# A change to a kernel

A Trainium2 kernel in raw Bass. Each change is traced through the code before it is run; then its result is given, and at the end why.

## The inputs

From the reference program:

~~~python
D_MODEL = 2048
BATCH = 1
SEQ = 1024
DEPTH = 1
CHUNK = 64
LEFT_CHUNKS = 8
N_BAND = LEFT_CHUNKS + 1
HEAD_DIM = 128
D_MIX = D_MODEL
D_A = D_MIX // 2
D_B = D_MIX - D_A
H_A = D_A // HEAD_DIM
H_B = D_B // HEAD_DIM
REL_CLIP = 128
H_IDX = 8
D_IDX = 64
TOPK_MAX = 256
Q_BLOCK = 128
D_PLE = 256
ROPE_THETA = 10000.0
LN_EPS = 1e-5
NEG = -1e30
ALPHA = (2.0 * DEPTH) ** 0.25
BETA = (8.0 * DEPTH) ** -0.25
SPLIT_SIZES = (D_A, D_A, D_A, D_A, D_B, HEAD_DIM, HEAD_DIM, D_B, H_IDX * D_IDX, D_IDX, H_IDX)
V_PARTS = (2, 6)
D_IN = sum(SPLIT_SIZES)
SPLIT_IDX = tuple(int(v) for v in np.cumsum(SPLIT_SIZES)[:-1])
kernel_name = 'hybrid_chunk_relpos_dsa_deepnorm'
_drawn_inputs = setup_inputs
def setup_inputs(seed: int = 0) -> dict:
    key = jax.random.key(seed)
    ks = jax.random.split(key, 14)
    f32 = jnp.float32
    x = jax.random.normal(ks[0], (BATCH, SEQ, D_MODEL), f32)
    p = jax.random.normal(ks[1], (DEPTH, BATCH, SEQ, D_PLE), f32)
    start = jax.random.randint(ks[2], (BATCH, 1), 0, 4096, dtype=jnp.int32)
    positions = start + jnp.arange(SEQ, dtype=jnp.int32)[None, :]
    col_scale = jnp.concatenate([jnp.full((n,), BETA if i in V_PARTS else 1.0, f32)
                                 for i, n in enumerate(SPLIT_SIZES)])
    w_in = jax.random.normal(ks[3], (DEPTH, D_MODEL, D_IN), f32) * (D_MODEL ** -0.5) * col_scale
    b_in = 0.01 * jax.random.normal(ks[4], (DEPTH, D_IN), f32)
    rel_bias = 0.2 * jax.random.normal(ks[5], (DEPTH, H_A, 2 * REL_CLIP + 1), f32)
    w_out = jax.random.normal(ks[6], (DEPTH, D_MIX, D_MODEL), f32) * (D_MIX ** -0.5) * BETA
    w_ple = jax.random.normal(ks[7], (DEPTH, D_PLE, D_MODEL), f32) * (D_PLE ** -0.5) * BETA
    w_ple_gate = jax.random.normal(ks[8], (DEPTH, D_MODEL, D_MODEL), f32) * (D_MODEL ** -0.5)
    b_ple_gate = 0.01 * jax.random.normal(ks[9], (DEPTH, D_MODEL), f32)
    ln_g = 1.0 + 0.02 * jax.random.normal(ks[10], (DEPTH, D_MODEL), f32)
    ln_b = 0.01 * jax.random.normal(ks[11], (DEPTH, D_MODEL), f32)
    return {'x': x, 'p': p, 'positions': positions, 'w_in': w_in, 'b_in': b_in, 'rel_bias': rel_bias,
            'w_out': w_out, 'w_ple': w_ple, 'w_ple_gate': w_ple_gate, 'b_ple_gate': b_ple_gate,
            'ln_g': ln_g, 'ln_b': ln_b}
def setup_inputs(seed=0):
    import zlib
    import numpy as np
    out = dict(_drawn_inputs(seed))
    spreads = {}
    factors = {'b_in': 8.0,
     'rel_bias': 8.0,
     'w_out': 3.039,
     'b_ple_gate': 54.87,
     'ln_g': 8.197,
     'ln_b': 16.649}
    for name, (base, spread) in spreads.items():
        noise = np.random.default_rng([zlib.crc32(name.encode()), seed]).standard_normal(out[name].shape)
        drawn = base * np.exp(spread * noise) if base else spread * noise
        out[name] = __import__('jax').numpy.asarray(drawn.astype(out[name].dtype))
    for name, factor in factors.items():
        out[name] = (out[name] * factor).astype(out[name].dtype)
    return out
~~~

## The kernel

This version passes the check below. Parts that the changes do not touch are left out, as marked.

~~~python
from contextlib import ExitStack
import numpy as np
import concourse.bass as bass
from concourse import mybir
F32 = mybir.dt.float32
F32R = mybir.dt.float32r
BF16 = mybir.dt.bfloat16
I32 = mybir.dt.int32
ALU = mybir.AluOpType
ACT = mybir.ActivationFunctionType
P = 128
SEQ = 1024
D_MODEL = 2048
D_IN = 6984
D_PLE = 256
CHUNK = 64
HEAD_DIM = 128
H_A = 8
H_B = 8
H_IDX = 8
D_IDX = 64
TOPK = 256
# ... lines 23 to 27 left out
NEG = -1e30
TAKEN = -3e38
KT = D_MODEL // P
ST = SEQ // P
HALF = SEQ // 2
COL = 512
BIAS_COLS = D_IN // P
COL_QA, COL_KA, COL_VA, COL_GA, COL_QB, COL_KB, COL_VB, COL_GB, COL_QI = 0, 8, 16, 24, 32, 40, 41, 42, 50
COL_KW = BIAS_COLS * P
KW = D_IDX + H_IDX
FIRST_PICKED = TOPK // P
BAND_TILES = 5
MASK_AT = [P, 0] + [2 * P + sum((j + 1) * P for j in range(FIRST_PICKED, b)) for b in range(FIRST_PICKED, ST)]
MASK_COLS = MASK_AT[-1] + SEQ
SCORE_AT = [None, None] + [m - 2 * P for m in MASK_AT[2:]]
# ... lines 43 to 58 left out
class Chain:
    def __init__(self, eng, sem):
        self.eng, self.sem, self.n, self.base = eng, sem, 0, 0
    def step(self, ins):
        ins.then_inc(self.sem, 1)
        self.n += 1
    def wait(self):
        hold(self.eng, self.sem, self.base + self.n)
    def link(self, ins):
        self.step(ins)
        self.wait()
    def enter(self, i, per):
        self.start, self.per, self.base, self.n = self.base + self.n, per, self.base + self.n + i * per, 0
    def leave(self, count):
        assert self.n == self.per, self.n
        self.base, self.n = self.start + count * self.per, 0
def f(ap):
    return ap.bitcast(F32)
def matmul3(nc, out, l_hi, l_lo, r_hi, r_lo, start, stop, **kw):
    nc.tensor.matmul(out, l_hi, r_hi, start=start, stop=False, **kw)
    nc.tensor.matmul(out, l_hi, r_lo, start=False, stop=False, **kw)
    return nc.tensor.matmul(out, l_lo, r_hi, start=False, stop=stop, **kw)
def load_index_block(nc, sem, m, io):
    with ExitStack() as ctx:
        st = Store(nc, ctx)
        RAW, PART = 2, 4
        w_raw = st.sb("iw_raw", [P, RAW, 4, P])
        w_hi = st.sb("iw_hi", [P, PART, 4, P], F32R)
        w_lo = st.sb("iw_lo", [P, PART, 4, P], F32R)
# ... lines 88 to 93 left out
        with ExitStack() as rows:
            x_row = Store(nc, rows).sb("x_row", [P, 2, D_MODEL])
        qi_hi = st.sb("qi_hi", [P, SEQ], F32R)
        qi_lo = st.sb("qi_lo", [P, SEQ], F32R)
        plain = st.sb("i_plain", [P, 2, COL])
# ... lines 99 to 101 left out
        proj = [st.ps(f"i_proj{n}", [P, 2, COL]) for n in range(2)]
        dots = [st.ps(f"i_dots{n}", [P, 2, COL]) for n in range(2)]
        x_ps = [dots[g // 2][:, g % 2, :].rearrange("p (k q) -> p k q", k=4) for g in range(4)]
# ... lines 105 to 107 left out
        x_in = [sem("x_in0"), sem("x_in1")]
        small_in, b_turned, b_ok = sem("small_in"), sem("b_turned"), sem("b_ok")
        x_turned, x_hi_ok, x_free = sem("x_turned"), sem("x_hi_ok"), sem("x_free")
        tab_steps, rest_ok, tab_ok, head_tab_out = sem("tab_steps"), sem("rest_ok"), sem("tab_ok"), sem("head_tab_out")
        rel_in, rel_ok, rel_out = sem("rel_in"), sem("rel_ok"), sem("rel_out")
        raw_in = [sem("iw_in0"), sem("iw_in1")]
        hi_ok, lo_ok, chunk_used = sem("iw_hi_ok"), sem("iw_lo_ok"), sem("iw_used")
        plain_ok, rope_steps, roped, part_hi, part_lo = (
# ... lines 116 to 118 left out
        x_rows = io["x"].rearrange("(t p) d -> t p d", p=P)
        tables = [(0, m.sin_i, rest, 0.0), (0, m.cos_i, rest, 0.25), (1, rest, rest, 0.0), (1, pos, pos, 0.25)]
        TILES = 5
        cols = [(COL_KW, KW)] + [((COL_QI + t) * P, P) for t in range(4)]
        w_rows = io["w_in"].rearrange("(c k p) n -> c p k n", k=4, p=P)
        steps = [(t, hh, b) for t in range(4) for b in range(FIRST_PICKED, ST) for hh in range(2)]
        PER_TILE = len(steps) // 4
        STEP_K = KT - PER_TILE
        def parts(t, h):
            at = slice(h * COL, (h + 1) * COL)
            return (ki_hi[0:D_IDX, at], ki_lo[0:D_IDX, at]) if t == 0 else (qi_hi[:, at], qi_lo[:, at])
# ... lines 130 to 149 stand in the diff
                sp.wait_ge(rel_ok, 1)
                sp.dma_start(io["rel_pad"][:, 0:3 * P - 1], rel[:, 0:3 * P - 1]).then_inc(rel_out, 16)
                sp.wait_ge(rel_out, 16)
                pad = io["rel_pad"]
                sp.dma_start(io["rel_skew"], bass.AP(tensor=pad.tensor, offset=pad.offset + P - 1,
# ... lines 155 to 157 left out
            def _(pool):
                nc.gpsimd.memset(m.ident, 0.0).then_inc(ident_zero, 1)
                pool.wait_ge(ident_zero, 1)
                nc.gpsimd.affine_select(out=m.ident, in_=m.ident, compare_op=ALU.not_equal, fill=1.0, base=0,
                                        pattern=[[-1, P]], channel_multiplier=1).then_inc(ident_ok, 1)
                for k in range(4 * TILES):
                    n = cols[k // 4][1]
                    pool.wait_ge(hi_ok, k + 1)
                    nc.gpsimd.tensor_tensor(w_lo[:, k % PART, :, 0:n], w_raw[:, k % RAW, :, 0:n],
                                            f(w_hi[:, k % PART, :, 0:n]), ALU.subtract).then_inc(lo_ok, 1)
# ... lines 168 to 183 stand in the diff
                        pe.wait_ge(score_ok, n - 1)
                    if n % PER_TILE == 0:
                        pe.wait_ge(part_lo, 2 * t + 3)
                    if b == ST // 2 and hh == 0:
                        pe.wait_ge(part_lo, 2 * t + 4)
                    rows, at = slice(D_IDX * hh, D_IDX * hh + D_IDX), slice(b * P, b * P + P)
                    for c0 in range(0, (b + 1) * P, COL):
                        c1 = min(c0 + COL, (b + 1) * P)
                        last = matmul3(nc, dots[n % 2][:, c0 // COL, 0:c1 - c0], qi_hi[rows, at], qi_lo[rows, at],
                                       ki_hi[rows, c0:c1], ki_lo[rows, c0:c1], True, True)
# ... lines 194 to 200 stand in the diff
                        pe.wait_ge(b_ok, 1)
                    for k in range(KT):
                        c = 4 * t + k // 4
                        if t >= 2 and k >= STEP_K:
                            dot((t - 2) * PER_TILE + k - STEP_K)
# ... lines 206 to 214 stand in the diff
                        for h in range(2):
                            for j in range(4):
                                last = nc.tensor.transpose(w_ps[:, h, bass.ts(j, H_IDX)], plain[D_IDX:KW, h, bass.ts(j, P)],
                                                           m.ident[D_IDX:KW, D_IDX:KW])
                            last.then_inc(wi_turned, 1)
                        pe.wait_ge(ki_both, 32)
                        pe.wait_ge(wi_ok, 1)
# ... lines 222 to 224 left out
            def _(act):
                act.dma_start(pos_i, io["positions"].partition_broadcast(P)).then_inc(small_in, 16)
                act.dma_start(rotary[:], io["rotary"]).then_inc(small_in, 16)
                act.dma_start(b_row[:], io["b_in"][0:BIAS_COLS * P].rearrange("(t p) -> t p", p=P)).then_inc(small_in, 16)
# ... lines 229 to 240 stand in the diff
                    if k >= PART:
                        act.wait_ge(chunk_used, k - PART + 1)
                    nc.scalar.copy(w_hi[:, k % PART, :, 0:n], w_raw[:, k % RAW, :, 0:n]).then_inc(hi_ok, 1)
                def table(n):
                    _, out, arg, _ = tables[n]
                    act.wait_ge(rest_ok, n + 1)
                    nc.scalar.activation(out, arg, ACT.Sin).then_inc(tab_ok, 1)
                def relu(n):
                    _, _, b = steps[n]
                    w = (b + 1) * P
# ... lines 251 to 273 stand in the diff
                            act.wait_ge(wi_turned, h + 1)
                        elif t:
                            act.wait_ge(part_lo, 2 * t - 1 + h)
                        nc.scalar.activation(plain[0:n, h, :], proj[t % 2][0:n, h, :], ACT.Identity, bias=bias[0:n, :])
                        for q in range(n // 32):
                            o = q ^ 1
                            last = nc.scalar.activation(swapped[32 * q:32 * q + 32, h, :], proj[t % 2][32 * o:32 * o + 32, h, :],
                                                        ACT.Identity, bias=bias[32 * o:32 * o + 32, :])
                        last.then_inc(plain_ok, 1)
                    for h in range(2):
                        act.wait_ge(roped, 2 * t + h + 1)
                        if t >= 2 and h == 0:
# ... lines 286 to 296 stand in the diff
            def _(dve):
                dve.sem_inc(x_free, 4)
                with dve.Fori(0, ST // 2) as i:
                    for j in range(2):
                        s = i * 2 + j
                        for g in range(4):
                            dve.wait_ge(x_hi_ok, 4 * s + g + 1)
                            part = (slice(None), slice(4 * g, 4 * g + 4), bass.ds(s * P, P))
                            nc.vector.tensor_tensor(m.x_lo[part], x_ps[g], f(m.x_hi[part]), ALU.subtract).then_inc(x_free, 1)
# ... lines 306 to 308 left out
                dve.wait_ge(small_in, 64)
                tc.link(nc.vector.tensor_copy(pos, pos_i))
                def table(n):
                    width, _, arg, quarter = tables[n]
                    if quarter == 0.0:
                        tc.link(nc.vector.tensor_scalar(ang, pos, rotary[:, width:width + 1], None, ALU.mult))
                    tc.link(nc.vector.tensor_scalar(turns, ang, 1.0 / (2 * np.pi), quarter, ALU.mult, ALU.add))
                    tc.link(nc.vector.tensor_scalar(turns, turns, ROUND, -ROUND, ALU.add, ALU.add))
                    if n in (1, 2):
                        dve.wait_ge(tab_ok, n)
                    tc.link(nc.vector.scalar_tensor_tensor(arg, turns, -TWO_PI_1, ang, ALU.mult, ALU.add))
                    tc.link(nc.vector.scalar_tensor_tensor(arg, turns, -TWO_PI_2, arg, ALU.mult, ALU.add))
                    tc.link(nc.vector.scalar_tensor_tensor(arg, turns, -TWO_PI_3, arg, ALU.mult, ALU.add))
                    if quarter:
                        tc.link(nc.vector.tensor_scalar(arg, arg, 0.5 * np.pi, None, ALU.add))
                    else:
                        tc.link(nc.vector.tensor_scalar(arg, arg, rotary[:, 2 + width:3 + width], None, ALU.mult))
                    nc.vector.tensor_scalar(arg, arg, PI_BELOW, -PI_BELOW, ALU.min, ALU.max).then_inc(rest_ok, 1)
# ... lines 327 to 330 left out
                ch = Chain(dve, rope_steps)
                def score(n):
                    t, hh, b = steps[n]
                    head, w = 2 * t + hh, (b + 1) * P
                    at = m.scores[:, SCORE_AT[b]:SCORE_AT[b] + w]
                    d = dots[n % 2][:].rearrange("p a c -> p (a c)")[:, 0:w]
                    wi = w_idx[:, b, head:head + 1]
                    dve.wait_ge(relu_ok, n + 1)
                    if head == 0:
                        nc.vector.tensor_scalar(at, d, wi, None, ALU.mult).then_inc(score_ok, 1)
                        return
                    dve.wait_ge(score_ok, n if hh else n - PER_TILE + 2)
                    nc.vector.scalar_tensor_tensor(at, d, wi, at, ALU.mult, ALU.add).then_inc(score_ok, 1)
                for t in range(TILES):
                    r = D_IDX if t == 0 else P
                    for h in range(2):
                        at = slice(h * COL, (h + 1) * COL)
                        dve.wait_ge(plain_ok, 2 * t + h + 1)
                        if t == 0 and h == 0:
                            dve.wait_ge(tab_ok, 2)
# ... lines 351 to 357 stand in the diff
                    if t == 0:
                        table(2)
                        table(3)
                        dve.wait_ge(wi_turned, 2)
                        nc.vector.tensor_scalar(w_idx[:].rearrange("p (h j) n -> p h (j n)", h=2), w_ps[:, :, 0:4 * H_IDX],
                                                H_IDX ** -0.5, None, ALU.mult).then_inc(wi_ok, 1)
                        dve.wait_ge(wi_ok, 1)
                    if t == 1:
                        dve.wait_ge(head_tab_out, 32)
# ... lines 367 to 369 left out
                for b in range(FIRST_PICKED, ST):
                    end = SCORE_AT[b] + (b + 1) * P
                    dve.wait_ge(score_ok, 4 * PER_TILE)
                    nc.vector.memset(m.scores[0:CHUNK, end - CHUNK:end], NEG).then_inc(corner_ok, 1)
                dve.wait_ge(corner_ok, ST - FIRST_PICKED)
def gate_block(nc, sem, m, io):
    with ExitStack() as ctx:
        st = Store(nc, ctx)
        SLOTS = 3
        w_raw = st.sb("gw_raw", [P, SLOTS, COL])
        w_hi = st.sb("gw_hi", [P, SLOTS, COL], F32R)
        w_lo = st.sb("gw_lo", [P, SLOTS, COL], F32R)
# ... lines 382 to 384 left out
        p_row = term[:, 0:4, :].rearrange("p a (b c) -> p (a b) c", b=2)
        bias = st.sb("pg_bias", [P, COL])
        best = st.sb("best", [P, ST, 8])
        bank = [st.ps(f"g_bank{s}", [P, COL]) for s in range(ST)]
        NP, NG = D_PLE // P, KT
        CH = NP + NG
# ... lines 391 to 408 stand in the diff
                        rows = io["w_ple"][c * P:(c + 1) * P] if c < NP else io["w_pg"][(c - NP) * P:(c - NP + 1) * P]
                        sp.dma_start(w_raw[:, c % SLOTS, :], rows[:, bass.ds(i * COL, COL)]).then_inc(raw_in[c % SLOTS], 16)
                        if c == SLOTS:
                            sp.wait_ge(bank_free, (i + 1) * ST)
                            sp.dma_start(bias[:], io["b_pg"][bass.ds(i * COL, COL)].partition_broadcast(P)).then_inc(bias_in, 16)
            @block.gpsimd
            def _(pool):
                pool.sem_inc(lo_ok, SLOTS)
                with pool.Fori(0, BLOCKS) as i:
                    for c in range(CH):
                        pool.wait_ge(hi_ok, i * CH + c + 1)
                        nc.gpsimd.tensor_tensor(w_lo[:, c % SLOTS, :], w_raw[:, c % SLOTS, :], f(w_hi[:, c % SLOTS, :]),
# ... lines 421 to 428 stand in the diff
                pe.wait_ge(p_lo_ok, ST)
                with pe.Fori(0, BLOCKS) as i:
                    for c in range(CH):
                        pe.wait_ge(lo_ok, i * CH + c + 1 + SLOTS)
                        for s in range(ST):
                            at = bass.ts(s, P)
# ... lines 435 to 438 left out
                            if c < NP:
                                last = matmul3(nc, bank[s][:], pt_hi[:, c, at], pt_lo[:, c, at], w_hi[:, c % SLOTS, :],
                                               w_lo[:, c % SLOTS, :], c == 0, c == NP - 1)
                            else:
                                k = c - NP
                                last = matmul3(nc, bank[s][:], m.x_hi[:, k, at], m.x_lo[:, k, at], w_hi[:, c % SLOTS, :],
                                               w_lo[:, c % SLOTS, :], k == 0, k == NG - 1)
                            if c == NP - 1:
                                last.then_inc(ple_done, 1)
                            elif c == CH - 1:
                                last.then_inc(gate_done, 1)
                            elif s == ST - 1:
                                last.then_inc(chunk_used, 1)
            counted = [c for c in range(CH) if c not in (NP - 1, CH - 1)]
            @block.scalar
            def _(act):
                def split_hi(i, c):
                    c, i = c % CH, i + c // CH
                    act.wait_ge(raw_in[c % SLOTS], 16 * (i * (CH // SLOTS) + c // SLOTS + 1))
                    old = c - SLOTS
                    if old % CH == NP - 1:
                        act.wait_ge(ple_done, (i + old // CH + 1) * ST)
                    elif old % CH == CH - 1:
                        if not (isinstance(i, int) and i == 0):
                            act.wait_ge(gate_done, i * ST)
                    elif old >= 0 or not (isinstance(i, int) and i == 0):
                        before = (i + old // CH) * len(counted) + counted.index(old % CH) + 1
                        act.wait_ge(chunk_used, before)
                    nc.scalar.copy(w_hi[:, c % SLOTS, :], w_raw[:, c % SLOTS, :]).then_inc(hi_ok, 1)
                def column_block(i, last):
                    for c in range(CH):
                        if c + 2 < CH or not last:
                            split_hi(i, c + 2)
                        if c == NP - 1:
                            for s in range(ST):
                                if s % 2 == 0 and not (isinstance(i, int) and i == 0):
                                    act.wait_ge(term_out[s // 2], 16 * i)
                                act.wait_ge(ple_done, i * ST + s + 1)
                                nc.scalar.copy(term[:, s, :], bank[s][:]).then_inc(ple_ok, 1)
                    for s in range(ST + 1):
                        if s < ST:
                            act.wait_ge(biased, i * ST + s + 1)
                            nc.scalar.activation(bank[s][:], bank[s][:], ACT.Sigmoid).then_inc(sigmoid_ok, 1)
                        if s and s % 2 == 0:
                            act.wait_ge(bank_free, i * ST + ST + s)
                            act.dma_start(out_cols[:, s - 2:s, bass.ds(i * COL, COL)], term[:, s - 2:s, :]).then_inc(term_out[s // 2 - 1], 16)
                for s in range(ST):
                    act.wait_ge(p_turned, s + 1)
                    nc.scalar.copy(pt_hi[:, :, bass.ts(s, P)], bank[s][:, 0:NP * P].rearrange("p (k q) -> p k q", k=NP)) \
                        .then_inc(p_hi_ok, 1)
                split_hi(0, 0)
                split_hi(0, 1)
                column_block(0, False)
# ... lines 492 to 499 stand in the diff
                for s in range(ST):
                    dve.wait_ge(p_hi_ok, s + 1)
                    part = (slice(None), slice(None), bass.ts(s, P))
                    nc.vector.tensor_tensor(pt_lo[part], bank[s][:, 0:NP * P].rearrange("p (k q) -> p k q", k=NP),
                                            f(pt_hi[part]), ALU.subtract).then_inc(p_lo_ok, 1)
                ch = Chain(dve, pick_steps)
                def rounds(first, n):
                    group = [FIRST_PICKED + (first + j) % PICKED for j in range(n)]
                    for b in group:
                        at = m.scores[:, SCORE_AT[b]:SCORE_AT[b] + (b + 1) * P]
                        ch.step(nc.vector.max(best[:, b, :], at))
                    ch.wait()
                    for b in group:
                        at = m.scores[:, SCORE_AT[b]:SCORE_AT[b] + (b + 1) * P]
# ... lines 514 to 523 stand in the diff
                            dve.wait_ge(gate_done, i * ST + s + 1)
                            nc.vector.tensor_tensor(bank[s][:], bank[s][:], bias[:], ALU.add).then_inc(biased, 1)
                        if s:
# ... lines 527 to 539 stand in the diff
        self.head = head
        self.group = group
        self.chunk0 = chunk0
        self.raw0 = raw0
# ... lines 544 to 557 left out
def heads_block(nc, sem, m, io):
    with ExitStack() as ctx:
        st = Store(nc, ctx)
        SLOTS, LEAD, KC = 4, 3, 2
        PER = KT // KC
        w_raw = st.sb("hw_raw", [P, SLOTS, KC, P])
        w_hi = st.sb("hw_hi", [P, SLOTS, KC, P], F32R)
        w_lo = st.sb("hw_lo", [P, SLOTS, KC, P], F32R)
# ... lines 566 to 571 left out
        tab = st.sb("h_tab", [P, 2, SEQ])
# ... lines 573 to 579 left out
        proj = m.proj
# ... lines 581 to 585 left out
        raw_in = [sem(f"hw_in{n}") for n in range(SLOTS)]
        hi_ok, lo_ok, chunk_used = sem("hw_hi_ok"), sem("hw_lo_ok"), sem("hw_used")
# ... lines 588 to 592 left out
        y_out, toep_in, band_steps, band_ok, tab_in = sem("y_out"), sem("toep_in"), sem("band_steps"), sem("band_ok"), sem("h_tab_in")
# ... lines 594 to 602 left out
        A_TURN, B_TURN = 4 * PER, 2 * PER
# ... lines 604 to 613 left out
        def turn_b(j, last=False):
            tiles = [] if last else [("q", COL_QB + 1 + j, True), ("g", COL_GB + 1 + j, False)]
            c0 = (H_A + 1) * A_TURN
# ... lines 617 to 630 left out
        def blocks_before(t, b):
            return t.head * ST + b
# ... lines 633 to 635 left out
        def positions(t):
            return range(max(KT * len(t.tiles), ATTEND if t.head is not None else 0))
# ... lines 638 to 642 left out
            return any(r == role for r, _, _ in t.tiles)
        def ropes(t, role):
            return any(r == role and rot for r, _, rot in t.tiles)
        w_rows = io["w_in"].rearrange("(c k p) n -> c p k n", k=KC, p=P)
# ... lines 647 to 656 stand in the diff
                        if c == 4 and t.group == "A" and not ropes(t, "q"):
                            h = 0 if t.head is None else t.head + 1
                            wait(sp, band_ok, h)
                            sp.dma_start(toeplitz, io["rel_skew"][bass.ds(h, 1), :, :].rearrange("h p n -> p (h n)")) \
                                .then_inc(toep_in, 16)
                all_turns(sp, run)
                last = turn_b(H_B - 1, last=True)
                for k in range(KT):
                    if k < 2:
                        sp.wait_ge(lo_ok, last.chunk0 - 2 * (1 - k))
# ... lines 667 to 669 left out
                    if k < LAST:
                        if k < 2:
                            sp.wait_ge(part_lo, last.parts0)
# ... lines 673 to 677 left out
            def _(pool):
                def run(t, more):
                    for c in range(PER * len(t.tiles)):
                        pool.wait_ge(hi_ok, t.chunk0 + (c + 1))
                        nc.gpsimd.tensor_tensor(w_lo[:, c % SLOTS, :, :], w_raw[:, c % SLOTS, :, :],
                                                f(w_hi[:, c % SLOTS, :, :]), ALU.subtract).then_inc(lo_ok, 1)
                        if c == 2 * PER and t.group == "A" and not ropes(t, "q"):
# ... lines 685 to 689 left out
                            nc.gpsimd.tensor_scalar(band[:, near:], toeplitz, 1 / SCALE, None, ALU.mult).then_inc(band_steps, 1)
                            nc.gpsimd.tensor_scalar(band[:, 0:near], toeplitz[:, 0:1].to_broadcast([P, near]), 1 / SCALE, None,
                                                    ALU.mult).then_inc(band_steps, 1)
                            hold(pool, band_steps, h * 3 + 2)
                            nc.gpsimd.memset(band[CHUNK:P, 0:CHUNK], NEG).then_inc(band_steps, 1)
# ... lines 695 to 701 left out
            def _(pe):
                def scores(t, b):
                    n, first = width(t, b)
# ... lines 705 to 709 left out
                    for c0 in range(0, n * P, COL):
                        c1 = min(c0 + COL, n * P)
                        at = slice(first * P + c0, first * P + c1)
                        last = matmul3(nc, s_ps[:, c0:c1], q_hi[:, bass.ts(b, P)], q_lo[:, bass.ts(b, P)], k_hi[:, at], k_lo[:, at],
                                       True, True)
                    last.then_inc(s_ok, 1)
                def turn_round(t, rnd, src_tiles):
                    wait(pe, turned_lo, rnd)
                    for j, i in enumerate(src_tiles):
                        last = nc.tensor.transpose(t_ps[:, bass.ts(j, P)], prob[:, bass.ts(i, P)], m.ident)
                    last.then_inc(turned, 1)
                def pv(t, b):
                    n, first = width(t, b)
                    rounds, before = block_rounds(b)
                    pe.wait_ge(turned_lo, t.round0 + (before + rounds))
                    pe.wait_ge(y_ok, blocks_before(t, b) + 1)
                    for i in range(n):
                        v_at = bass.ts(first + i, P)
                        nc.tensor.matmul(o_ps[:, 0:2 * P], v_hi[:, v_at], pt[:, i, :, :], start=i == 0, stop=False)
                        last = nc.tensor.matmul(o_ps[:, 0:P], v_lo[:, v_at], pt[:, i, 0, :], start=False, stop=i == n - 1)
                    last.then_inc(pv_ok, 1)
                def out_product(t, k):
                    pe.wait_ge(o_lo_ok, k + 1)
                    pe.wait_ge(y_lo_ok, k + 1)
                    for s in range(HALF // P):
# ... lines 735 to 738 left out
                        last = matmul3(nc, proj[s // 2][:, bass.ts(s % 2, COL)], y_hi[:, k, bass.ts(s, P)], y_lo[:, k, bass.ts(s, P)],
                                       o_hi[:, k % 2, :], o_lo[:, k % 2, :], k == 0, k == KT - 1)
                    last.then_inc(o_used, 1)
                def run(t, more):
                    for pos in positions(t):
# ... lines 744 to 782 left out
                        for h in range(2):
                            at = slice(h * COL, (h + 1) * COL)
                            last = matmul3(nc, proj[tile % 2][:, at], w_hi[:, c % SLOTS, pos % KC, :], w_lo[:, c % SLOTS, pos % KC, :],
# ... lines 786 to 796 left out
            def _(act):
                def split_hi(t, c):
                    act.wait_ge(raw_in[c % SLOTS], (t.raw0 + (c // SLOTS + 1)) * 16)
                    wait(act, chunk_used, t.chunk0 + (c - SLOTS + 1))
                    nc.scalar.copy(w_hi[:, c % SLOTS, :, :], w_raw[:, c % SLOTS, :, :]).then_inc(hi_ok, 1)
# ... lines 802 to 817 left out
                def run(t, more):
                    for pos in positions(t):
# ... lines 820 to 828 left out
                        if t.head is not None and pos < ATTEND:
                            for r in range(2):
                                if pos - r in TURN_AT:
                                    b = TURN_AT.index(pos - r)
                                    rounds, before = block_rounds(b)
# ... lines 834 to 845 left out
                        for role in "qk":
# ... lines 847 to 851 left out
                            for h in range(2):
                                at = slice(h * COL, (h + 1) * COL)
                                number = 2 * (role == "k") + h
                                if ropes(t, role):
                                    read, _, split = ROPE[role][h]
                                    if pos == read:
                                        act.wait_ge(part_lo, t.parts0 + number)
                                        hold(act, chunk_used, t.chunk0 + done // KC)
                                        nc.scalar.activation(plain, proj[done // KT - 1][:, at], ACT.Identity, bias=bias)
                                        for lo, hi in ((0, 64), (64, 0)):
                                            last = nc.scalar.activation(swapped[lo:lo + 64, :], proj[done // KT - 1][hi:hi + 64, at],
                                                                        ACT.Identity, bias=bias[hi:hi + 64, :])
                                        last.then_inc(rope_read, 1)
                                    if pos == split:
                                        act.wait_ge(roped, t.reads0 + (number + 1))
                                        wait(act, s_ok, blocks_before(t, ST))
                                        nc.scalar.copy(part(role, h)[0], plain).then_inc(part_hi, 1)
                                elif pos == PLAIN[role][h][0]:
                                    if t.head is not None:
                                        act.wait_ge(s_ok, blocks_before(t, ST))
                                    hold(act, chunk_used, t.chunk0 + done // KC)
                                    nc.scalar.activation(part(role, h)[0], proj[done // KT - 1][:, at], ACT.Identity, bias=bias) \
                                        .then_inc(part_hi, 1)
                        if has(t, "v"):
# ... lines 876 to 881 stand in the diff
                                    .then_inc(v_read, 1)
                            for r in range(V_ROUNDS):
                                if pos == done + 3 + 2 * r:
                                    if r == 0 and t.head is not None:
                                        act.wait_ge(pv_ok, blocks_before(t, ST) + 1)
                                    turned_part(t, r0 + r, v_tiles(v_hi, r), 4)
                        if pos % KC == 1 and pos < KT * len(t.tiles):
                            c = pos // KC + LEAD
                            if c < PER * len(t.tiles) or more:
                                split_hi(t, c)
                    if t.head is not None:
                        act.wait_ge(y_ok, blocks_before(t, ST) + 1)
                    if not t.tiles:
                        nc.scalar.copy(y_hi[:, LAST, HALF:], gate[:, HALF:]).then_inc(y_hi_ok, 1)
                    elif t.head is not None:
                        act.dma_start(io["y"][bass.ds(t.head, 1), :, :].rearrange("h p s -> p (h s)"), gate[:]).then_inc(y_out, 16)
                act.sem_inc(exp_ok, 1)
                act.sem_inc(y_out, 16)
                first = turn_a(0, peeled=True)
# ... lines 901 to 905 left out
            def _(dve):
# ... lines 907 to 909 left out
                def run(t, more):
                    for pos in positions(t):
# ... lines 912 to 922 left out
                        if t.head is not None and pos < ATTEND:
# ... lines 924 to 933 left out
                            for r in range(2):
                                if pos - r in TURN_AT:
                                    b = TURN_AT.index(pos - r)
                                    rounds, before = block_rounds(b)
# ... lines 938 to 1007 left out
def out_block(nc, sem, m, io):
    with ExitStack() as ctx:
        st = Store(nc, ctx)
        RAW, SLOTS, STAGES = 4, 4, 3
        w_raw = st.sb("ow_raw", [P, RAW, COL])
        w_hi = st.sb("ow_hi", [P, SLOTS, COL], F32R)
        w_lo = st.sb("ow_lo", [P, SLOTS, COL], F32R)
# ... lines 1015 to 1024 left out
        raw_in = [sem(f"ow_in{n}") for n in range(RAW)]
        stage_in = [sem(f"stage_in{n}") for n in range(STAGES)]
        hi_ok, lo_ok, chunk_used, out_done, bank_free = (
            sem("ow_hi_ok"), sem("ow_lo_ok"), sem("ow_used"), sem("out_done"), sem("o_bank_free"))
# ... lines 1029 to 1042 left out
        w_rows = io["w_out"].rearrange("(k p) n -> k p n", p=P)
# ... lines 1044 to 1104 left out
                def product(bank, c, s, release):
                    half, k = c[0] // NQ, c[1]
                    at = bass.ts(half * NS + s, P)
                    hi, lo = parts(c)
                    last = matmul3(nc, bank[s], y_hi[:, k, at], y_lo[:, k, at], hi, lo, k == 0, k == KT - 1)
                    if k == KT - 1:
                        last.then_inc(out_done, 1)
                    elif release:
                        last.then_inc(chunk_used, 1)
# ... lines 1114 to 1139 left out
                def split_hi(n, c):
                    act.wait_ge(raw_in[n % RAW], 16 * (n // RAW + 1))
                    q, k = c
                    if held(c):
                        act.wait_ge(out_done, (q - 2) * NS)
                    elif plain.index(c) >= SLOTS:
                        old = plain[plain.index(c) - SLOTS]
                        if old in counted:
                            act.wait_ge(chunk_used, counted.index(old) + 1)
                        else:
                            act.wait_ge(out_done, old[0] * NS)
                    nc.scalar.copy(parts(c)[0], w_raw[:, n % RAW, :]).then_inc(hi_ok, 1)
# ... lines 1152 to 1259 left out
        def sem(name):
            return ctx.enter_context(nc.semaphore(name))
        top = Store(nc, ctx)
        m.x_hi = top.sb("x_hi", [P, KT, SEQ], F32R)[:]
        m.x_lo = top.sb("x_lo", [P, KT, SEQ], F32R)[:]
        until_out = ExitStack()
        st = Store(nc, until_out)
        m.ident = st.sb("ident", [P, P])[:]
# ... lines 1268 to 1271 left out
        m.mask = tab_or_mask[:, 0:MASK_COLS // 2].bitcast(BF16)
        with ExitStack() as until_picked:
            m.scores = Store(nc, until_picked).sb("scores", [P, SCORE_COLS])[:]
            load_index_block(nc, sem, m, io)
            gate_block(nc, sem, m, io)
        m.proj = [top.ps("proj0", [P, SEQ]), top.ps("proj1", [P, SEQ])]
# ... lines 1278 to 1287 left out
def kernel(x, p, positions, w_in, b_in, rel_bias, w_out, w_ple, w_ple_gate, b_ple_gate, ln_g, ln_b):
# ... lines 1289 to 1298 left out
    io, feeds = {}, {}
    for name, a in arrays.items():
        a = np.ascontiguousarray(a)
        feeds[f"in_{name}"] = a
        io[name] = nc.dram_tensor(f"in_{name}", a.shape, mybir.dt.from_np(a.dtype), kind="ExternalInput").ap()
    for name, shape in {"head_tab": (2, P, SEQ), "gate_term": (SEQ, D_MODEL), "rel_pad": (H_A, 3 * P), "rel_skew": (H_A, P, 2 * P),
                        "y": (H_A + H_B, HEAD_DIM, SEQ)}.items():
        io[name] = nc.dram_tensor(f"scratch_{name}", shape, F32, kind="Internal").ap()
    io["out"] = nc.dram_tensor("out_dram", (SEQ, D_MODEL), F32, kind="ExternalOutput").ap()
# ... lines 1308 to 1310 left out
~~~

## The check

Each version is built for the chip and then run in the instruction-level simulator with its race detector on. The run must end, and the outputs must be finite and agree with the reference within bounds. A version can fail by a data race, a semaphore race, a deadlock, NaN or inf, wrong values, a read of memory that it has not written, or a refusal by the build. The simulator fills memory that was never written with NaN and refuses most reads of bytes that still belong to an earlier tile. The race detector takes semaphore waits and drains, with what follows from them, as order. Queue order serves between TensorE's matmuls and transposes, except in the row-tile case below; on another engine it does not order a compute instruction's write after an earlier compute instruction's read, whatever the distance. It also counts as data races, when nothing orders them, two engines on one PSUM bank and 32-partition quadrant, reads included; two matmuls from different row tiles of one tiling mode into one bank and quadrant; and two Pool instructions in which different Q7 cores both read or both write the same 16 partitions, the cores being counted from each operand's start partition. A wait on an engine's compute instruction covers its earlier compute instructions. Most reads of SBUF or PSUM bytes last written under another tensor's name are refused, padding included.

## Change 1, to the kernel above

~~~diff
--- before.py
+++ after.py
@@ -130,20 +130,23 @@
         with nc.Block() as block:
             @block.sync
             def _(sp):
-                for j in range(2):
-                    sp.dma_start(x_row[:, j, :], x_rows[j]).then_inc(x_in[j], 16)
-                with sp.Fori(1, ST // 2) as i:
-                    for j in range(2):
-                        sp.wait_ge(x_free, 4 * (i * 2 + j))
-                        sp.dma_start(x_row[:, j, :], x_rows[bass.ds(i * 2 + j, 1), :, :].rearrange("t p d -> p (t d)")) \
-                            .then_inc(x_in[j], 16)
-                for t, (c0, n) in enumerate(cols):
-                    for c in range(4):
-                        k = 4 * t + c
-                        if k >= RAW:
-                            sp.wait_ge(lo_ok, k - RAW + 1)
-                        sp.dma_start(w_raw[:, k % RAW, :, 0:n], w_rows[c, :, :, c0:c0 + n]).then_inc(raw_in[k % RAW], 16)
-                    if t == 1:
+                def x_tile(s):
+                    if s >= 2:
+                        sp.wait_ge(x_free, 4 * s)
+                    sp.dma_start(x_row[:, s % 2, :], x_rows[s]).then_inc(x_in[s % 2], 16)
+                def w_chunk(k):
+                    c0, n = cols[k // 4]
+                    if k >= RAW:
+                        sp.wait_ge(lo_ok, k - RAW + 1)
+                    sp.dma_start(w_raw[:, k % RAW, :, 0:n], w_rows[k % 4, :, :, c0:c0 + n]).then_inc(raw_in[k % RAW], 16)
+                for s in range(ST):
+                    x_tile(s)
+                    if s in (2, 4):
+                        w_chunk(s - 2)
+                        w_chunk(s - 1)
+                for k in range(4, 4 * TILES):
+                    w_chunk(k)
+                    if k == 7:
                         sp.wait_ge(part_lo, 2)
                         sp.dma_start(f(ki_hi[D_IDX:P, :]), f(ki_hi[0:D_IDX, :])).then_inc(ki_both, 16)
                         sp.dma_start(f(ki_lo[D_IDX:P, :]), f(ki_lo[0:D_IDX, :])).then_inc(ki_both, 16)
@@ -168,16 +171,30 @@
             @block.tensor
             def _(pe):
                 pe.wait_ge(ident_ok, 1)
+                def turn_group(s, j, x_count, g):
+                    pe.wait_ge(x_in[j], x_count)
+                    pe.wait_ge(x_free, 4 * s + g + 1)
+                    for k in range(4):
+                        last = nc.tensor.transpose(x_ps[g][:, k, :], x_row[:, j, bass.ts(4 * g + k, P)], m.ident)
+                    last.then_inc(x_turned, 1)
+                def product(t, k, h):
+                    c, n, at = 4 * t + k // 4, cols[t][1], slice(h * COL, (h + 1) * COL)
+                    return matmul3(nc, proj[t % 2][0:n, h, :], w_hi[:, c % PART, k % 4, 0:n], w_lo[:, c % PART, k % 4, 0:n],
+                                   m.x_hi[:, k, at], m.x_lo[:, k, at], k == 0, k == KT - 1)
+                with pe.Fori(0, ST // 4) as i:
+                    for j in range(2):
+                        for g in range(4):
+                            turn_group(i * 2 + j, j, 16 * (i + 1), g)
+                for n in range(4 * (ST // 2)):
+                    s, g = ST // 2 + n // 4, n % 4
+                    turn_group(s, s % 2, 16 * (s // 2 + 1), g)
+                    if n == 0:
+                        pe.wait_ge(x_free, 4 * (ST // 2 + 1))
+                    if n % 4 == 0:
+                        pe.wait_ge(lo_ok, n // 4 + 1)
+                    product(0, n, 0)
                 pe.wait_ge(small_in, 64)
                 nc.tensor.transpose(b_ps, b_row[:], m.ident[0:BIAS_COLS, 0:BIAS_COLS]).then_inc(b_turned, 1)
-                with pe.Fori(0, ST // 2) as i:
-                    for j in range(2):
-                        pe.wait_ge(x_in[j], 16 * (i + 1))
-                        for g in range(4):
-                            pe.wait_ge(x_free, 4 * (i * 2 + j) + g + 1)
-                            for k in range(4):
-                                last = nc.tensor.transpose(x_ps[g][:, k, :], x_row[:, j, bass.ts(4 * g + k, P)], m.ident)
-                            last.then_inc(x_turned, 1)
                 def dot(n):
                     t, hh, b = steps[n]
                     if n >= 2:
@@ -194,7 +211,6 @@
                     last.then_inc(dots_ok, 1)
                 pe.wait_ge(x_free, 4 * (ST + 1))
                 for t in range(TILES):
-                    n = cols[t][1]
                     if t >= 2:
                         pe.wait_ge(plain_ok, 2 * t - 2)
                     if t == 1:
@@ -206,9 +222,8 @@
                         if k % 4 == 0:
                             pe.wait_ge(lo_ok, c + 1)
                         for h in range(2):
-                            at = slice(h * COL, (h + 1) * COL)
-                            last = matmul3(nc, proj[t % 2][0:n, h, :], w_hi[:, c % PART, k % 4, 0:n], w_lo[:, c % PART, k % 4, 0:n],
-                                           m.x_hi[:, k, at], m.x_lo[:, k, at], k == 0, k == KT - 1)
+                            if t or h:
+                                last = product(t, k, h)
                         if k % 4 == 3:
                             last.then_inc(chunk_used, 1)
                     if t == 1:
@@ -229,12 +244,13 @@
                 act.dma_start(m.kw_bias, io["b_in"][COL_KW:D_IN].rearrange("(p a) -> p a", a=1)).then_inc(small_in, 16)
                 act.dma_start(rel[:, P - 1:3 * P - 1], io["rel_bias"][:, N_REL - 1:0:-1], allow_slow_non_contiguous=True) \
                     .then_inc(rel_in, 16)
-                with act.Fori(0, ST // 2) as i:
-                    for j in range(2):
-                        s = i * 2 + j
-                        for g in range(4):
-                            act.wait_ge(x_turned, 4 * s + g + 1)
-                            nc.scalar.copy(m.x_hi[:, 4 * g:4 * g + 4, bass.ds(s * P, P)], x_ps[g]).then_inc(x_hi_ok, 1)
+                def x_parts(first, end):
+                    with act.Fori(first, end) as i:
+                        for j in range(2):
+                            s = i * 2 + j
+                            for g in range(4):
+                                act.wait_ge(x_turned, 4 * s + g + 1)
+                                nc.scalar.copy(m.x_hi[:, 4 * g:4 * g + 4, bass.ds(s * P, P)], x_ps[g]).then_inc(x_hi_ok, 1)
                 def split_hi(k):
                     n = cols[k // 4][1]
                     act.wait_ge(raw_in[k % RAW], 16 * (k // RAW + 1))
@@ -251,23 +267,36 @@
                     d = dots[n % 2][:].rearrange("p a c -> p (a c)")[:, 0:w]
                     act.wait_ge(dots_ok, n + 1)
                     nc.scalar.activation(d, d, ACT.Relu, scale=D_IDX ** -0.5).then_inc(relu_ok, 1)
-                for k in range(2):
-                    split_hi(k)
+                x_parts(0, ST // 4)
+                split_hi(0)
+                split_hi(1)
+                x_parts(ST // 4, ST // 4 + 1)
+                split_hi(2)
+                split_hi(3)
+                x_parts(ST // 4 + 1, ST // 2)
                 table(0)
                 table(1)
                 for t in range(TILES):
                     n = cols[t][1]
                     for c in range(4):
-                        k = 4 * t + c + 2
-                        if k < 4 * TILES:
+                        k = 4 * t + c + 3
+                        if c and k < 4 * TILES:
                             split_hi(k)
+                        if t == 1 and c >= 2:
+                            table(c)
+                            act.wait_ge(tab_ok, c + 1)
+                            act.dma_start(io["head_tab"][c - 2], tables[c][1]).then_inc(head_tab_out, 16)
                         if t >= 2:
                             for j in range(max(4 * c, STEP_K), 4 * c + 4):
                                 relu((t - 2) * PER_TILE + j - STEP_K)
                     bias = m.kw_bias if t == 0 else m.b_col[:, COL_QI + t - 1:COL_QI + t]
+                    act.wait_ge(chunk_used, 4 * (t + 1))
+                    if t < TILES - 1:
+                        split_hi(4 * t + 7)
                     if t == 0:
+                        act.wait_ge(small_in, 64)
+                    if t == 1:
                         act.wait_ge(b_ok, 1)
-                    act.wait_ge(chunk_used, 4 * (t + 1))
                     for h in range(2):
                         if t == 1:
                             act.wait_ge(part_lo, h + 1)
@@ -286,11 +315,6 @@
                             act.wait_ge(dots_ok, (t - 1) * PER_TILE)
                         hi, _ = parts(t, h)
                         nc.scalar.copy(hi, plain[0:hi.shape[0], h, :]).then_inc(part_hi, 1)
-                    if t == 0:
-                        for n, name in ((2, 0), (3, 1)):
-                            table(n)
-                            act.wait_ge(tab_ok, n + 1)
-                            act.dma_start(io["head_tab"][name], tables[n][1]).then_inc(head_tab_out, 16)
                 for n in range(3 * PER_TILE, 4 * PER_TILE):
                     relu(n)
             @block.vector
@@ -351,7 +375,6 @@
                         ch.step(nc.vector.tensor_tensor(plain[0:r, h, :], plain[0:r, h, :], m.cos_i[0:r, at], ALU.mult))
                         ch.link(nc.vector.tensor_tensor(swapped[0:r, h, :], swapped[0:r, h, :], m.sin_i[0:r, at], ALU.mult))
                         nc.vector.tensor_tensor(plain[0:r, h, :], plain[0:r, h, :], swapped[0:r, h, :], ALU.add).then_inc(roped, 1)
-                    for h in range(2):
                         hi, lo = parts(t, h)
                         dve.wait_ge(part_hi, 2 * t + h + 1)
                         nc.vector.tensor_tensor(lo, plain[0:r, h, :], f(hi), ALU.subtract).then_inc(part_lo, 1)
@@ -391,18 +414,20 @@
         BLOCKS = D_MODEL // COL
         ROUNDS = TOPK // 8 // BLOCKS
         PICKED = ST - FIRST_PICKED
-        p_in, bias_in = sem("p_in"), sem("pg_bias_in")
+        p_in, bias_in = [sem(f"p_in{n}") for n in range(ST // 2)], sem("pg_bias_in")
         raw_in = [sem(f"gw_in{n}") for n in range(SLOTS)]
         hi_ok, lo_ok, chunk_used = sem("gw_hi_ok"), sem("gw_lo_ok"), sem("gw_used")
         p_turned, p_hi_ok, p_lo_ok = sem("p_turned"), sem("p_hi_ok"), sem("p_lo_ok")
         ple_done, ple_ok, gate_done, biased, sigmoid_ok, bank_free = (
             sem("ple_done"), sem("ple_ok"), sem("gate_done"), sem("g_biased"), sem("sigmoid_ok"), sem("g_bank_free"))
         term_out, pick_steps = [sem(f"term_out{n}") for n in range(ST // 2)], sem("pick_steps")
+        m.terms_stored = [(s, 16 * BLOCKS) for s in term_out]
         out_cols = io["gate_term"].rearrange("(t p) n -> p t n", p=P)
         with nc.Block() as block:
             @block.sync
             def _(sp):
-                sp.dma_start(p_row, io["p"].rearrange("(t p) d -> p t d", p=P)).then_inc(p_in, 16)
+                for n in range(len(p_in)):
+                    sp.dma_start(p_row[:, 2 * n:2 * n + 2, :], io["p"].rearrange("(n t p) d -> n p t d", p=P, t=2)[n]).then_inc(p_in[n], 16)
                 with sp.Fori(0, BLOCKS) as i:
                     for c in range(CH):
                         sp.wait_ge(lo_ok, i * CH + c + 1)
@@ -421,8 +446,8 @@
                                                 ALU.subtract).then_inc(lo_ok, 1)
             @block.tensor
             def _(pe):
-                pe.wait_ge(p_in, 16)
                 for s in range(ST):
+                    pe.wait_ge(p_in[s // 2], 16)
                     for k in range(NP):
                         last = nc.tensor.transpose(bank[s][:, bass.ts(k, P)], p_row[:, s, bass.ts(k, P)], m.ident)
                     last.then_inc(p_turned, 1)
@@ -492,8 +517,6 @@
                 with act.Fori(1, BLOCKS - 1) as i:
                     column_block(i, False)
                 column_block(BLOCKS - 1, True)
-                for n in range(ST // 2):
-                    act.wait_ge(term_out[n], 16 * BLOCKS)
             @block.vector
             def _(dve):
                 dve.sem_inc(bank_free, ST)
@@ -514,10 +537,8 @@
                         ch.step(nc.vector.match_replace(out=at, in_to_replace=best[:, b, :], in_values=at, imm_value=TAKEN))
                     ch.wait()
                 EACH = PICKED * ROUNDS // KT
-                with dve.Fori(0, BLOCKS) as i:
-                    ch.enter(i, 2 * PICKED * ROUNDS)
-                    for c in range(KT):
-                        rounds(c * EACH, EACH)
+                def column_block(i, pick):
+                    pick()
                     dve.wait_ge(bias_in, 16 * (i + 1))
                     for s in range(ST + 1):
                         if s < ST:
@@ -527,13 +548,22 @@
                             dve.wait_ge(sigmoid_ok, i * ST + s)
                             nc.vector.tensor_tensor(term[:, s - 1, :], bank[s - 1][:], term[:, s - 1, :], ALU.mult) \
                                 .then_inc(bank_free, 1)
-                ch.leave(BLOCKS)
-                for b in range(FIRST_PICKED, ST):
-                    w = (b + 1) * P
-                    ch.step(nc.vector.tensor_scalar(m.mask[:, MASK_AT[b]:MASK_AT[b] + w], m.scores[:, SCORE_AT[b]:SCORE_AT[b] + w],
-                                                    0.5 * TAKEN, NEG, ALU.is_gt, ALU.mult))
-                ch.link(nc.vector.memset(m.mask[:, 0:2 * P], 0.0))
-                ch.link(nc.vector.memset(m.mask[0:CHUNK, 2 * P - CHUNK:2 * P], NEG))
+                def picks():
+                    for c in range(KT):
+                        rounds(c * EACH, EACH)
+                def picks_and_masks():
+                    picks()
+                    for b in range(FIRST_PICKED, ST):
+                        w = (b + 1) * P
+                        ch.step(nc.vector.tensor_scalar(m.mask[:, MASK_AT[b]:MASK_AT[b] + w], m.scores[:, SCORE_AT[b]:SCORE_AT[b] + w],
+                                                        0.5 * TAKEN, NEG, ALU.is_gt, ALU.mult))
+                    ch.link(nc.vector.memset(m.mask[:, 0:2 * P], 0.0))
+                    ch.link(nc.vector.memset(m.mask[0:CHUNK, 2 * P - CHUNK:2 * P], NEG))
+                with dve.Fori(0, BLOCKS - 1) as i:
+                    ch.enter(i, 2 * PICKED * ROUNDS)
+                    column_block(i, picks)
+                ch.leave(BLOCKS - 1)
+                column_block(BLOCKS - 1, picks_and_masks)
 class Turn:
     def __init__(self, tiles, head, group, chunk0, raw0, round0, parts0, reads0):
         self.tiles = tiles
@@ -647,10 +677,13 @@
         with nc.Block() as block:
             @block.sync
             def _(sp):
-                sp.dma_start(tab[:], io["head_tab"].rearrange("c p s -> p c s")).then_inc(tab_in, 16)
                 def run(t, more):
                     for c in range(PER * len(t.tiles)):
                         role, tile, _ = t.tiles[c // PER]
+                        if t.head is None and c == 4:
+                            for s, count in m.terms_stored:
+                                sp.wait_ge(s, count)
+                            sp.dma_start(tab[:], io["head_tab"].rearrange("c p s -> p c s")).then_inc(tab_in, 16)
                         wait(sp, lo_ok, t.chunk0 + (c - SLOTS + 1))
                         sp.dma_start(w_raw[:, c % SLOTS, :, :], w_rows[c % PER, :, :, bass.ds(tile * P, P)]) \
                             .then_inc(raw_in[c % SLOTS], 16)
@@ -876,6 +909,8 @@
                             done = role_at(t, "v")
                             r0 = t.round0 + (0 if t.head is None else HEAD_ROUNDS)
                             if pos == done + 1:
+                                if t.head is None:
+                                    act.wait_ge(tab_in, 16)
                                 wait(act, turned, r0)
                                 hold(act, chunk_used, t.chunk0 + done // KC)
                                 nc.scalar.activation(prob[:], proj[0][:], ACT.Identity, bias=m.b_col[:, bass.ds(t.tiles[2][1], 1)]) \
~~~

### Trace

1. Hunks in order.
   - Index `sync`: x tiles and weight chunks share one queue order (`x_row`, `w_raw`, `x_in`, `raw_in`, `x_free`, `lo_ok`).
   - Index `tensor`: `turn_group` and `product`; tiles 4 to 7 are interleaved with `product(0, n, 0)` into `proj[0]`, half 0; the `b_ps` transpose moves after them.
   - PE tile loop: `product` replaces the inline call and t=0, h=0 is skipped.
   - `scalar`: `x_parts` in three pieces around `split_hi(0..3)`; later splits move (`k = 4*t+c+3`, plus `split_hi(4*t+7)`); `table(2)` and `table(3)` move into t=1; the `b_ok` wait moves to t=1.
   - `vector`: the two h loops merge.
   - Gate: `p_in` becomes four semaphores; `terms_stored` is new; the final `term_out` waits go; the mask work moves before the last block's bias and product work.
   - Heads: the `tab` load moves to c == 4 after the `term_out` counts; ACT gains a `tab_in` wait.

2. x loads. `x_free` starts at 4 and gains 4 per tile. `x_tile(2)` waits 8, which is tile 0 finished; `x_tile(7)` waits 28, which is tiles 0 to 5 finished. The slot `s % 2` is therefore free. PE waits `x_in[j]` at 16*(s//2+1): 16, 16, 32, ..., 64. The next increment of one `x_in` comes only after all four groups of the earlier tile, so no wait can be met by a later load.

3. Can the new queue order hang? `w_chunk(0)` and `w_chunk(1)` come after x2 with no slot wait. x3 (12) and x4 (16) need tiles 0 to 2. `w_chunk(2)` waits `lo_ok` 1, hence `split_hi(0)`, which ACT issues after tile 3; x3 is already queued. `w_chunk(3)` needs `lo_ok` 2, also after tile 3. x5 follows, and ACT's second `x_parts` does tiles 4 and 5, then chunks 2 and 3. PE reaches n=8 (`lo_ok` 3) with tile 5 turned at n=7, and n=12 (`lo_ok` 4) follows. No cycle appears.

4. Early products. At n=0, `pe.wait_ge(x_free, 4 * (ST // 2 + 1))` is 20, which is 16 groups done, so x columns 0 to 511 are complete in `x_hi` and `x_lo` (DVE waits on ACT's `x_hi_ok`). Later ACT copies go to columns 512 and up. `proj` and `dots` take 2 banks each of four tensors, all 8 banks, so `x_ps` transposes land outside `proj[0]`. The start flag at k=0 and stop at k=15 hold per bank half, and h=1 has its own bank.

5. Could the late `b_ps` transpose overwrite the h=0 sum? The `b_ps` definition is left out. `if t == 1: pe.wait_ge(b_ok, 1)` guards the first write to `proj[1]`, which fits `b_ps` lying there; nothing printed places it in `proj[0]`. At t=0 ACT needs only `kw_bias`, covered by `small_in` 64 (four DMAs of 16); `b_col` is read from t=1 on, after `b_ok`.

6. Split order. Chunks 0 to 3 come first, then t=0 gives 4, 5, 6 and, after `chunk_used` 4, chunk 7; t=1 gives 8, 9, 10, 11; t=3 ends at 19. Each k appears once and in order. `split_hi(4)` needs `chunk_used` 1, and `chunk_used` is incremented on the h=1 product, issued after the h=0 product of that chunk. MATMULs complete in program order by the Trainium skill's TensorE page, so slot reuse holds.

7. What did the old position of the splits order besides the weights? The old loop had `k = 4*t + c + 2`: at t=0, chunks 2 to 5, then the t=0 `plain` activations, and at t=1 chunks 6 and 7. Now `split_hi(4 * t + 7)` runs at t=0 directly before `for h in range(2):` and the `plain` activations. Every waiter on `lo_ok` up to 8 therefore loses any order after those writes.

8. Who reads `plain` at t=1? PE, after its sixteen k steps: `nc.tensor.transpose(w_ps[:, h, bass.ts(j, H_IDX)], plain[D_IDX:KW, h, bass.ts(j, P)], ...)`. Rows 64 to 71 of `plain` are written by ACT at t=0: `nc.scalar.activation(plain[0:n, h, :], proj[t % 2][0:n, h, :], ...)` with n = 72. DVE's rope at t=0 touches rows 0 to 63 only.

9. PE's waits between t=0 and that transpose are all printed: `b_ok` 1 at t=1, then `lo_ok` 5, 6, 7, 8 at k = 0, 4, 8, 12, and `if t == 1:` is followed at once by the transposes. `plain_ok` is waited on only for t >= 2. Before the change `lo_ok` 7 led through Pool's `hi_ok` 7 to `split_hi(6)`, an ACT instruction after the `plain` writes. After the change `lo_ok` 8 leads to `split_hi(7)`, an ACT instruction before them.

10. Does another path close it? `b_ok` comes from DVE before its tile loop. `raw_in` of chunk 7 rests on `lo_ok` 6, and the `part_lo` 2 wait in `sync` comes after `w_chunk(7)`. ACT's `chunk_used` 4 orders PE before ACT, the wrong direction. The wait `wi_turned` protects the later overwrite of `plain`, not this read. So the t=0 write of `plain[64:72]` by ACT and the PE read are unordered. In practice 96 matmuls of t=1 probably give ACT time to write first, so the bytes may be right; the race detector still counts it, because elapsed time is no wait.

11. Head tables. ACT at t=1, c=2 waits `rest_ok` 3, which DVE gives after `part_lo` 2 and before its `wi_turned` wait; `head_tab_out` 32 then comes from DMAs ACT issues itself. No cycle.

12. DVE merge: for h=0 it waits `part_hi` 2t+1 before h=1's rope. ACT fills both halves of `plain` first, then gives `part_hi` on `roped` 2t+1. This closes.

13. Gate. `p_in[s // 2]` covers tiles 2n and 2n+1 of the same `p_row` view. Picks: EACH = 6*8/16 = 3, 16 calls of 2*3 steps give 96 = `per`, so `leave(3)` passes its assertion, and the last block continues from that base. Masks follow `picks` through `ch.wait()`.

14. Heads. `tab` is loaded after `term_out` reaches 64 on each semaphore, and ACT waits `tab_in` 16. What else overlays `term` lies in omitted lines and cannot be settled.

15. Weighing. Steps 2 to 6 and 11 to 13 close; step 14 stays partly open. Steps 7 to 10 give a missing order on every schedule: moving chunk 7's split before the `plain` writes takes away the only path from ACT's `plain[64:72]` to the `w_ps` transposes. A read of old bytes (G) would require ACT to lag the whole of t=1's products, which is less likely than the detector's report. The forecast is a data race on `plain` between ACT and PE in the index block.

Verdict before the run: it fails with a data race (chance of passing: 4 in 100).

### Result

The version failed with a data race.

~~~text
RaceCondition: Single-core race (core 0)
READ(i_plain) without proper synchronization with prior op WRITE(i_plain) which is Activation instruction #48, but this READ is only synchronized with Activation instructions through #47.
Prior Instruction I-1331 : ACT Activation wait:S[small_in]>=64 out=[dt.float32@i_plain_set:[[1024, 72], [1, 512]]] in=[dt.float32@i_proj0_set:[[1024, 72], [1, 512]], dt.float32@kw_bias_set:[[1, 72], [1, 1]], 1, 0] func=ActivationFunctionType.Identity 
Current Instruction I-550 :  PE Matmult out=[dt.float32@i_dots1_set:[[1024, 128], [1, 8]]] in=[dt.float32@ident_set+8256:[[128, 8], [1, 8]], dt.float32@i_plain_set+65536:[[1024, 8], [1, 128]]] start_tensor_calc=True stop_tensor_calc=True is_transpose=True tile_size=(32, 128) tile_position=(64, 0) 
~~~

## Trying a fix

Steps 7 to 10 found it. Activation #48 is tile 0's `plain` write (72 rows, from `proj[0]`); #47 is `split_hi(7)`, the last one that PE's `lo_ok` 8 covers. The read is the `w_ps` transpose, which needs `plain_ok` before each half.

~~~diff
--- before.py
+++ after.py
@@ -229,4 +229,5 @@
                     if t == 1:
                         for h in range(2):
+                            pe.wait_ge(plain_ok, h + 1)
                             for j in range(4):
                                 last = nc.tensor.transpose(w_ps[:, h, bass.ts(j, H_IDX)], plain[D_IDX:KW, h, bass.ts(j, P)],
~~~

At tile 0, ACT increments `plain_ok` once per half, after that half's `plain` write, so counts 1 and 2 cover both reads. ACT needs only `chunk_used` 4, chunk 7 and `small_in` 64 to get there, none of which waits on these transposes, so no cycle arises. The remaining risk is a fault hidden until now, chiefly in the heads block, where left-out tensors may overlay `term` before its stores finish. A pass is more likely than not. Chance of passing: 77 in 100.

The patched version passed the check.

The run confirms that the two `plain_ok` waits close the race and that nothing it hid fails the check; the patched version was not run on a chip. The patch cures the fault: counts 1 and 2 each order one half of the reads, and hold PE besides only for that half's `swapped` writes, the last of which carries the increment. It takes back no line of the change; PE can only be held until ACT's tile 0 writes are done. The forecast's `term` overlay rested on left-out lines, and this check showed no such fault. Its list of what ACT needs leaves out `rest_ok` 2, for which `table(1)` waits earlier in ACT's queue; the run ended, so no cycle came of it.

## Why change 1 failed

An instruction is ordered after another engine's compute instruction only when its waits, or its own queue's earlier waits, lead back to that instruction or to a later compute instruction or drain of that engine, directly or through other engines. That rule comes from the check's description and the message. In the passing kernel `k = 4 * t + c + 2` put splits 6 and 7 after the t=0 `plain` writes, so `lo_ok` 7 and 8 carried the order.

The Trainium skill's architecture page calls unsynchronised access a real hazard. On a chip (not run) wrong `w_idx` values are possible if ACT lags, though the bytes may often be right.

The trace in hindsight. The forecast was right, by the real cause. Steps 7 to 10 decided it, above all step 9's "After the change `lo_ok` 8 leads to `split_hi(7)`, an ACT instruction before them".

Step 15 is false in "would require ACT to lag the whole of t=1's products". The `plain` writes follow `split_hi(7)`, and PE waits for that split at k = 12. The lag has to span only k = 12 to 15, which is 4 * 2 * 3 = 24 matmuls; step 10's 96 is the count for all of t=1.

Step 5 (`b_ps`), step 10 (`b_ok` from DVE) and step 14 (overlays of `term`) rested on left-out lines. The patched version, which adds one line with a wait per half, shows that none of them fails this check.

To carry over. When a change moves a producer's instruction earlier in its queue, find every consumer whose wait on that instruction, direct or through another engine, also carried the order of the accesses it moved past, here `lo_ok` standing in for `plain_ok`.
